# Broadcasting the first RMSNorm gain on-chip through TensorE and PSUM, with filler transposes at kernel start

A Trainium2 kernel in raw Bass, reviewed for correctness before it was run.

## The reference

~~~python
import jax, jax.numpy as jnp
from jax import lax
import numpy as np
D_MODEL = 1024
BATCH = 1
SEQ = 1024
DEPTH = 1
DEC_BATCH = 1
DEC_SEQ = 32
PAST_LEN = 128
CHUNK = 64
D_MIX = D_MODEL
HEAD_DIM = 64
ATTN_WIDTH = D_MIX // 2
N_HEADS = ATTN_WIDTH // HEAD_DIM
N_KV_HEADS = 2
GQA_REP = N_HEADS // N_KV_HEADS
WINDOW = 128
WIN_CHUNKS = WINDOW // CHUNK
WIN_KEEP = WINDOW
ATTN_SCALE = HEAD_DIM ** -0.5
NEG_BIG = -1e30
GMLP_WIDTH = D_MIX - ATTN_WIDTH
GMLP_CHUNK = 128
GMLP_GROUPS = 4
GMLP_GROUP_DIM = GMLP_WIDTH // GMLP_GROUPS
Q_COLS = N_HEADS * HEAD_DIM
KV_COLS = N_KV_HEADS * HEAD_DIM
IN_COLS = Q_COLS + 2 * KV_COLS + 2 * GMLP_WIDTH
SPLITS = (Q_COLS, Q_COLS + KV_COLS, Q_COLS + 2 * KV_COLS, Q_COLS + 2 * KV_COLS + GMLP_WIDTH)
D_FF = -(-8 * D_MODEL // (3 * 256)) * 256
kernel_name = "hybrid_swa_sink_gmlp_streaming_step"
def rms_norm(x, g, eps=1e-6):
    xf = x.astype(jnp.float32)
    y = xf * lax.rsqrt(jnp.mean(xf * xf, axis=-1, keepdims=True) + eps)
    return (y * g.astype(jnp.float32)).astype(x.dtype)
def group_layer_norm(x, g, b, eps=1e-5):
    xs = x.reshape(x.shape[:-1] + (GMLP_GROUPS, GMLP_GROUP_DIM)).astype(jnp.float32)
    mu = jnp.mean(xs, axis=-1, keepdims=True)
    var = jnp.mean(jnp.square(xs - mu), axis=-1, keepdims=True)
    y = (xs - mu) * lax.rsqrt(var + eps)
    y = y * g.reshape(GMLP_GROUPS, GMLP_GROUP_DIM).astype(jnp.float32) + b.reshape(GMLP_GROUPS, GMLP_GROUP_DIM).astype(jnp.float32)
    return y.astype(x.dtype)
def project(h, w_in):
    z = h @ w_in
    q, k, v, u, g = jnp.split(z, SPLITS, axis=-1)
    lead = h.shape[:-1]
    q = q.reshape(lead + (N_KV_HEADS, GQA_REP, HEAD_DIM))
    k = k.reshape(lead + (N_KV_HEADS, HEAD_DIM))
    v = v.reshape(lead + (N_KV_HEADS, HEAD_DIM))
    return q, k, v, u, g
def sink_probs(scores, mask, sinks):
    s = sinks.astype(jnp.float32).reshape(N_KV_HEADS, GQA_REP, 1, 1)
    scores = jnp.where(mask, scores, NEG_BIG)
    m = jnp.maximum(jnp.max(scores, axis=-1, keepdims=True), s)
    p = jnp.exp(scores - m)
    return p / (jnp.sum(p, axis=-1, keepdims=True) + jnp.exp(s - m))
def window_attention_prompt(q, k, v, sinks):
    B, T = q.shape[0], q.shape[1]
    nc = T // CHUNK
    qc = q.reshape(B, nc, CHUNK, N_KV_HEADS, GQA_REP, HEAD_DIM).astype(jnp.float32)
    kc = k.reshape(B, nc, CHUNK, N_KV_HEADS, HEAD_DIM)
    vc = v.reshape(B, nc, CHUNK, N_KV_HEADS, HEAD_DIM)
    def band(x):
        parts = [jnp.pad(x, ((0, 0), (j, 0), (0, 0), (0, 0), (0, 0)))[:, :nc] for j in range(WIN_CHUNKS - 1, -1, -1)]
        return jnp.concatenate(parts, axis=2)
    kb, vb = band(kc), band(vc)
    shift = jnp.repeat(jnp.arange(WIN_CHUNKS - 1, -1, -1), CHUNK)
    valid = jnp.arange(nc)[:, None] >= shift[None, :]
    mask = valid[None, :, None, None, None, :]
    scores = jnp.einsum('bnqkrd,bnskd->bnkrqs', qc, kb.astype(jnp.float32)) * ATTN_SCALE
    probs = sink_probs(scores, mask, sinks)
    out = jnp.einsum('bnkrqs,bnskd->bnqkrd', probs.astype(v.dtype), vb)
    return out.reshape(B, T, ATTN_WIDTH)
def window_attention_sample(q, k, v, cache_k, cache_v, sinks):
    S = q.shape[1]
    keys = jnp.concatenate([cache_k.astype(k.dtype), k], axis=1)
    vals = jnp.concatenate([cache_v.astype(v.dtype), v], axis=1)
    key_pos = jnp.concatenate([PAST_LEN - WIN_KEEP + jnp.arange(WIN_KEEP), PAST_LEN + jnp.arange(S)])
    q_pos = PAST_LEN + jnp.arange(S)
    dchunk = (q_pos // CHUNK)[:, None] - (key_pos // CHUNK)[None, :]
    mask = (dchunk >= 0) & (dchunk < WIN_CHUNKS)
    scores = jnp.einsum('bqkrd,bskd->bkrqs', q.astype(jnp.float32), keys.astype(jnp.float32)) * ATTN_SCALE
    probs = sink_probs(scores, mask, sinks)
    out = jnp.einsum('bkrqs,bskd->bqkrd', probs.astype(vals.dtype), vals)
    return out.reshape(q.shape[0], S, ATTN_WIDTH), keys[:, -WIN_KEEP:], vals[:, -WIN_KEEP:]
def gmlp_prompt(u, g, ln_g, ln_b, w_sp, b_sp):
    B, T = u.shape[0], u.shape[1]
    vn = group_layer_norm(jax.nn.gelu(g, approximate=False), ln_g, ln_b)
    vb = vn.reshape(B, T // GMLP_CHUNK, GMLP_CHUNK, GMLP_GROUPS, GMLP_GROUP_DIM)
    mix = jnp.einsum('gts,bnsgc->bntgc', jnp.tril(w_sp), vb) + b_sp.T[:, :, None]
    gate = mix.reshape(B, T, GMLP_GROUPS, GMLP_GROUP_DIM)
    ua = jax.nn.gelu(u, approximate=False).reshape(B, T, GMLP_GROUPS, GMLP_GROUP_DIM)
    return (ua * gate).reshape(B, T, GMLP_WIDTH)
def gmlp_sample(u, g, ln_g, ln_b, w_sp, b_sp):
    DB, S = u.shape[0], u.shape[1]
    vn = group_layer_norm(jax.nn.gelu(g, approximate=False), ln_g, ln_b)
    mix = jnp.einsum('gts,bsgc->btgc', jnp.tril(w_sp)[:, :S, :S], vn) + b_sp.T[:S, :, None]
    ua = jax.nn.gelu(u, approximate=False).reshape(DB, S, GMLP_GROUPS, GMLP_GROUP_DIM)
    return (ua * mix).reshape(DB, S, GMLP_WIDTH), vn.reshape(DB, S, GMLP_WIDTH)
def swiglu(h, w_gate, w_up, w_down):
    return (jax.nn.silu(h @ w_gate) * (h @ w_up)) @ w_down
def setup_inputs(seed: int = 0) -> dict:
    key = jax.random.key(seed)
    ks = jax.random.split(key, 20)
    f32 = jnp.float32
    nrm = lambda k, shape, s: (jax.random.normal(k, shape, f32) * s)
    return {
        "x_prompt": nrm(ks[0], (BATCH, SEQ, D_MODEL), 1.0),
        "x_sample": nrm(ks[1], (DEC_BATCH, DEC_SEQ, D_MODEL), 1.0),
        "cache_attn_k": nrm(ks[2], (DEPTH, DEC_BATCH, WIN_KEEP, N_KV_HEADS, HEAD_DIM), 1.0),
        "cache_attn_v": nrm(ks[3], (DEPTH, DEC_BATCH, WIN_KEEP, N_KV_HEADS, HEAD_DIM), 1.0),
        "g_mix": 1.0 + nrm(ks[4], (DEPTH, D_MODEL), 0.05),
        "w_in": nrm(ks[5], (DEPTH, D_MODEL, IN_COLS), D_MODEL ** -0.5),
        "attn_sinks": nrm(ks[6], (DEPTH, N_HEADS), 0.5),
        "gmlp_ln_g": 1.0 + nrm(ks[7], (DEPTH, GMLP_WIDTH), 0.05),
        "gmlp_ln_b": nrm(ks[8], (DEPTH, GMLP_WIDTH), 0.02),
        "gmlp_w_spatial": nrm(ks[9], (DEPTH, GMLP_GROUPS, GMLP_CHUNK, GMLP_CHUNK), GMLP_CHUNK ** -0.5),
        "gmlp_b_spatial": 1.0 + nrm(ks[10], (DEPTH, GMLP_GROUPS, GMLP_CHUNK), 0.1),
        "w_out": nrm(ks[11], (DEPTH, D_MIX, D_MODEL), D_MIX ** -0.5),
        "g_ffn": 1.0 + nrm(ks[12], (DEPTH, D_MODEL), 0.05),
        "w_gate": nrm(ks[13], (DEPTH, D_MODEL, D_FF), D_MODEL ** -0.5),
        "w_up": nrm(ks[14], (DEPTH, D_MODEL, D_FF), D_MODEL ** -0.5),
        "w_down": nrm(ks[15], (DEPTH, D_FF, D_MODEL), D_FF ** -0.5),
        "g_final": 1.0 + nrm(ks[16], (D_MODEL,), 0.05),
    }
def reference(x_prompt, x_sample, cache_attn_k, cache_attn_v, g_mix, w_in, attn_sinks, gmlp_ln_g, gmlp_ln_b,
              gmlp_w_spatial, gmlp_b_spatial, w_out, g_ffn, w_gate, w_up, w_down, g_final):
    yp, ys = x_prompt, x_sample
    kp_list, vp_list, ks_list, vs_list, gs_list = [], [], [], [], []
    for l in range(DEPTH):
        hp = rms_norm(yp, g_mix[l])
        q, k, v, u, g = project(hp, w_in[l])
        a = window_attention_prompt(q, k, v, attn_sinks[l])
        m = gmlp_prompt(u, g, gmlp_ln_g[l], gmlp_ln_b[l], gmlp_w_spatial[l], gmlp_b_spatial[l])
        yp = yp + jnp.concatenate([a, m], axis=-1) @ w_out[l]
        kp_list.append(k[:, -WIN_KEEP:])
        vp_list.append(v[:, -WIN_KEEP:])
        hs = rms_norm(ys, g_mix[l])
        q, k, v, u, g = project(hs, w_in[l])
        a, k_buf, v_buf = window_attention_sample(q, k, v, cache_attn_k[l], cache_attn_v[l], attn_sinks[l])
        m, g_rows = gmlp_sample(u, g, gmlp_ln_g[l], gmlp_ln_b[l], gmlp_w_spatial[l], gmlp_b_spatial[l])
        ys = ys + jnp.concatenate([a, m], axis=-1) @ w_out[l]
        ks_list.append(k_buf)
        vs_list.append(v_buf)
        gs_list.append(g_rows)
        yp = yp + swiglu(rms_norm(yp, g_ffn[l]), w_gate[l], w_up[l], w_down[l])
        ys = ys + swiglu(rms_norm(ys, g_ffn[l]), w_gate[l], w_up[l], w_down[l])
    y_prompt = rms_norm(yp, g_final)
    y_sample = rms_norm(ys, g_final)
    state_attn_k_prompt = jnp.stack(kp_list)
    state_attn_v_prompt = jnp.stack(vp_list)
    state_attn_k_sample = jnp.stack(ks_list)
    state_attn_v_sample = jnp.stack(vs_list)
    state_gmlp_v_sample = jnp.stack(gs_list)
    return (y_prompt, y_sample, state_attn_k_prompt, state_attn_v_prompt, state_attn_k_sample, state_attn_v_sample, state_gmlp_v_sample)
_drawn_inputs = setup_inputs
def setup_inputs(seed=0):
    import zlib
    import numpy as np
    out = dict(_drawn_inputs(seed))
    spreads = {}
    factors = {'attn_sinks': 8.0, 'gmlp_ln_b': 2.955}
    for name, (base, spread) in spreads.items():
        noise = np.random.default_rng([zlib.crc32(name.encode()), seed]).standard_normal(out[name].shape)
        drawn = base * np.exp(spread * noise) if base else spread * noise
        out[name] = __import__('jax').numpy.asarray(drawn.astype(out[name].dtype))
    for name, factor in factors.items():
        out[name] = (out[name] * factor).astype(out[name].dtype)
    return out
~~~

## The kernel before

This version passed the check below.

Parts that the change does not touch are left out, as marked.

~~~python
from contextlib import ExitStack
import concourse.bass as bass
from concourse import mybir
F32 = mybir.dt.float32
F32R = mybir.dt.float32r
ALU = mybir.AluOpType
ACT = mybir.ActivationFunctionType
AX_X = mybir.AxisListType.X
P = 128
D = 1024
SEQ, DEC = 1024, 32
TOK = SEQ + DEC
ROWS = SEQ // P + 1
SAMPLE = ROWS - 1
BLOCKS = 3
BLK_ROWS = 3
BLK_W = [384, 384, 288]
KT = D // P
DH = 64
N_HEADS = 8
PAIRS = 4
GROUPS = 4
Q0, K0, V0, U0, G0 = 0, 512, 640, 768, 1280
SCALE = DH ** -0.5
NEG_BIG = -1e30
D_FF = 2816
STEPS = D_FF // P
CHUNKS = STEPS // 2
PRODUCTS = 7
# ... lines 30 to 32 left out
X_OF = {P1: X_B11, P6: X_T2, P5: X_T1, P7: X_T3, P2: X_B21, P3: X_B22, P4: X_T4}
KH = KT // 2
HALF = 2 * P
BANK_1, BANK_6, BANK_A, BANK_B = [2, 4], [3, 5], [0, 6], [1, 7]
OUT_ORDER = [0, 1, 2, 3, 4, 5, 6, 8, 7]
STAGES = 7
STAGE_PRODUCT = [P1, P2, P6, P5, P3, P7, P4]
F_B11, F_B21, F_T2, F_T1, F_B22, F_T3, F_T4 = range(STAGES)
PLAIN_OF = {F_B11: (0, 0), F_B21: (1, 0), F_B22: (1, 1)}
T_OF = {F_T1: 0, F_T2: 1, F_T3: 2, F_T4: 3}
A_A11, A_S2, A_S1, A_S4, A_S3, A_A12, A_A22 = range(STAGES)
A_OF = {P1: A_A11, P2: A_A12, P6: A_S2, P5: A_S1, P3: A_S4, P7: A_S3, P4: A_A22}
TILES = 4
GROUP = 2
GROUP_PAIRS = [2, 2, 2, 2, 2, 1]
GROUPS_A_FORM = len(GROUP_PAIRS)
RING = 8
STAGED_FORMS = 3
DOWN_A, DOWN_B = [5, 4, 3, 2], [0, 1, 6, 7]
SAMPLE_BANK = DOWN_B[3]
QUARTERS = [slice(DEC * x, DEC * x + DEC) for x in range(4)]
SAMPLE_RUN = -(-STEPS // 4)
SAMPLE_TURNS = {(0, 3): 2, (0, 5): 2, (1, 1): 2, (1, 2): 2, (1, 3): 2, (1, 4): 1,
                (3, 0): 2, (3, 2): 2, (3, 4): 2, (4, 0): 2, (4, 2): 2, (4, 3): 1}
EARLY_SLOTS, LATE_SLOTS = 4, 2
RAW_LOADS = {(1, 2): range(4, 6), (1, 5): range(6, 8), (2, 1): range(8, 10), (2, 3): range(10, 11),
# ... lines 59 to 65 left out
PIECES = 4
LAST_ORDER = [0, 2, 4, 6, 8, 1, 3, 5, 7]
LAST_TILE = LAST_ORDER[-1]
PROJ = [("v", 0), ("g", 0), ("g", 1), ("g", 2), ("g", 3), ("u", 0), ("u", 1),
        ("k", 0), ("q", 0), ("q", 1), ("q", 2), ("q", 3), ("u", 2), ("u", 3)]
LATE_U = 12
PROJ_BLOCKS = [(0, 0), (1, 0), (0, 1), (1, 1), (0, 2), (1, 2)] + [
    (t, b) for t in range(2, len(PROJ)) for b in range(BLOCKS)]
N_PROJ = len(PROJ)
N_BLOCKS = len(PROJ_BLOCKS)
ATTN_BLOCK = PROJ_BLOCKS.index((PROJ.index(("q", 1)), 0))
# ... lines 77 to 80 left out
STAGE = 3
UNIT_WOUT = N_PROJ
UNIT_FFN = UNIT_WOUT + KT
UNITS = 5 * PAIRS
# ... lines 85 to 132 left out
SCHEDULE = make_schedule()
STAGED = [item[1] for item in SCHEDULE if item[0] == "split"]
PLACE = {unit: n for n, unit in enumerate(STAGED)}
# ... lines 136 to 144 left out
SIDE = {}
# ... lines 146 to 148 left out
N_SIDE = len(SIDE)
# ... lines 150 to 171 left out
def build(nc, a, o):
    x_rows = [a["x_prompt"][0, P * i:P * i + P, :] for i in range(SAMPLE)] + [a["x_sample"][0]]
    y_rows = [o["y_prompt"][0, P * i:P * i + P, :] for i in range(SAMPLE)] + [o["y_sample"][0]]
    with ExitStack() as ctx:
        def sb(name, shape, dt=F32):
            return ctx.enter_context(nc.sbuf_tensor(name, shape, dt))
        def sem(name):
            return ctx.enter_context(nc.semaphore(name))
        WORK = 15616
# ... lines 181 to 185 left out
        h_late = sb("h_late", [P, 2, KT, BLK_W[2]], F32R)
        h_first = sb("h_first", [P, 2, KT, BLK_W[0]], F32R)
        h_mid = sb("h_mid", [P, 2, KT, BLK_W[1]], F32R)
        h_blocks = [h_first, h_mid, h_late]
        wbuf_at = -(-nc.sbuf_base // 32) * 32
        wbuf = sb("wbuf", [P, KT * 2 * D], F32R)
        stage_at = -(-nc.sbuf_base // 32) * 32
        stage = sb("stage", [P, STAGE, D])
        gain = sb("gain", [P, D])
        wsp_at = -(-nc.sbuf_base // 32) * 32
        wsp_t = sb("wsp_t", [P, GROUPS, P])
        bsp = sb("bsp", [P, GROUPS, P])
        ident = sb("ident", [P, P])
        neg_half = sb("neg_half", [P, 9])
        neg_row = sb("neg_row", [1, DH])
        one_row = sb("one_row", [1, DH])
        sumsq = sb("sumsq", [P, 3 * ROWS])
        meansq = sb("meansq", [P, 3 * ROWS])
        rstd = sb("rstd", [P, 3 * ROWS])
        last_sq = sb("last_sq", [P, 2])
        last_mean = sb("last_mean", [P, 1])
        ln_st = sb("ln_st", [P, ROWS, 6])
        ln_mv = sb("ln_mv", [P, ROWS, 2])
        ln_var = sb("ln_var", [P, ROWS])
        ln_rstd = sb("ln_rstd", [P, ROWS])
        sink8 = sb("sink8", [P, N_HEADS])
        sink = sb("sink", [P, PAIRS, 2, 2])
        nsink = sb("nsink", [P, PAIRS, 2, 2])
        smx = sb("smx", [P, 4, 4])
        nmax = sb("nmax", [P, 4, 4])
        sink_in = sb("sink_in", [P, 4, 4])
# ... lines 217 to 236 left out
        w_hl = wbuf[:, :].rearrange("p (s h c) -> p s h c", s=KT, h=2)
        def place(name, shape, at, dt=F32):
            return nc.alloc_sbuf_tensor_at(name, shape, dt, offset=at)
        sample_cat = place("sample_cat", [P, KT, 2, DEC], trans_at, F32R)
# ... lines 241 to 278 left out
        y_scratch = nc.dram_tensor("y_scratch", [TOK, D], F32)
        act_scratch = nc.dram_tensor("act_scratch", [CHUNKS * STAGES, P, 512], F32)
        t_scratch = nc.dram_tensor("t_scratch", [4 * CHUNKS, P, 512], F32)
        sample_scratch = nc.dram_tensor("sample_scratch", [DEC, D_FF], F32)
        def y_row(i):
            return y_ring[i % 2][row_parts(OUT_ORDER[i]), :]
        def y_acc_row(i):
            return y_sample[:, :] if i == SAMPLE else [y_even, y_odd][i % 2][:, i // 2, :]
        def h_tile(i):
            c0 = P * (i % BLK_ROWS)
            return h_blocks[i // BLK_ROWS][:, :, :, c0:c0 + (P if i != SAMPLE else DEC)]
        def form_columns(i):
            return i // 4, slice(P * (i // 2 % 2), P * (i // 2 % 2) + P)
        ps = ctx.enter_context(nc.psum_tensor("ps", [P, 8, 512], F32))
        x_landed = [sem(f"x_landed{i}") for i in range(4)]
        y_landed = [sem(f"y_landed{i}") for i in range(2)]
        y_spilled = [sem(f"y_spilled{i}") for i in range(2)]
        stage_landed = [sem(f"stage_landed{i}") for i in range(STAGE)]
        gain_landed = sem("gain_landed")
        wsp_landed = sem("wsp_landed")
        small_landed = sem("small_landed")
        sink_landed = sem("sink_landed")
        cache_landed = sem("cache_landed")
        states_out = sem("states_out")
        v_state_out = sem("v_state_out")
        k_state_out = sem("k_state_out")
        g_state_out = [sem(f"g_state_out{i}") for i in range(2)]
        y_out = sem("y_out")
        last_squared = sem("last_squared")
        last_begun = sem("last_begun")
        last_scaled = sem("last_scaled")
        pool_consts = sem("pool_consts")
        tril_ready = sem("tril_ready")
        sumsq_ready = sem("sumsq_ready")
        meansq_ready = sem("meansq_ready")
# ... lines 314 to 463 left out
        def _(sp):
# ... lines 465 to 487 left out
                            c0 = Q0 + DH * (j + 4 * h)
                            sp.dma_start(d3[:, :, DH * h:DH * h + DH],
                                         w_in[:, :, c0:c0 + DH]).then_inc(landed, 16)
                    else:
                        c0 = {"k": K0, "v": V0, "u": U0, "g": G0}[kind] + P * j
                        columns(dst, landed, w_in, c0)
                else:
                    k = n - UNIT_WOUT
                    for h in range(2):
                        r0 = DH * (k + 4 * h) if k < PAIRS else P * k + DH * h
                        sp.dma_start(dst[DH * h:DH * h + DH, :], w_out[r0:r0 + DH, :]).then_inc(landed, 16)
            def load_rows(i):
                if i >= 4:
                    sp.wait_ge(xn_ready, i - 3)
                sp.dma_start(xin[row_parts(i), i % 4, :], x_rows[i]).then_inc(x_landed[i % 4], 16)
            load_rows(0)
            sp.dma_start(gain[:, :], a["g_mix"][0].partition_broadcast(P)).then_inc(gain_landed, 16)
            load_rows(1)
            load_rows(2)
            load_unit(0)
            load_rows(3)
            load_unit(1)
            sp.dma_start(wsp, a["gmlp_w_spatial"][0].rearrange("g t s -> t g s")).then_inc(wsp_landed, 16)
            load_rows(4)
            load_rows(5)
            load_unit(2)
            load_rows(6)
            load_rows(7)
            load_rows(8)
            sp.dma_start(ln_g, a["gmlp_ln_g"][0].partition_broadcast(P)).then_inc(small_landed, 16)
            sp.dma_start(ln_b, a["gmlp_ln_b"][0].partition_broadcast(P)).then_inc(small_landed, 16)
            sp.dma_start(bsp[:, :, :], a["gmlp_b_spatial"][0].partition_broadcast(P)).then_inc(small_landed, 16)
            sp.dma_start(kc_nat, a["cache_attn_k"][0, 0, DH:P].rearrange("t h d -> t (h d)")).then_inc(cache_landed, 16)
            sp.dma_start(v_sample[DEC:DEC + DH, :],
                         a["cache_attn_v"][0, 0, DH:P].rearrange("t h d -> t (h d)")).then_inc(cache_landed, 16)
            load_unit(3)
            sp.dma_start(sink8[:, :], a["attn_sinks"][0].partition_broadcast(P)).then_inc(sink_landed, 16)
            sp.wait_ge(xn_ready, ROWS)
            sp.dma_start(gain[:, :], a["g_ffn"][0].partition_broadcast(P)).then_inc(gain_landed, 16)
            for name, cache in (("state_attn_k_sample", "cache_attn_k"), ("state_attn_v_sample", "cache_attn_v")):
                sp.dma_start(o[name][0, 0, 0:P - DEC], a[cache][0, 0, DEC:P]).then_inc(states_out, 16)
            g_state_after = {8: 0, 9: 1, 10: 2, 12: 3}
            for n in range(4, UNIT_FFN):
                load_unit(STAGED[n])
                if n == 7:
                    sp.wait_ge(side_freed, SIDE[("turn", "v", 0, 2)] + 1)
                    sp.dma_start(o["state_attn_v_prompt"][0, 0].rearrange("t h d -> t (h d)"),
                                 v_nat[:, 7, :]).then_inc(v_state_out, 16)
# ... lines 536 to 542 left out
                if n == 16:
                    sp.wait_ge(side_freed, SIDE[("turn", "k", 0, 0)] + 1)
                    sp.dma_start(o["state_attn_k_prompt"][0, 0].rearrange("t h d -> t (h d)"),
                                 k_state[:, 0, :]).then_inc(k_state_out, 16)
# ... lines 547 to 576 left out
            sp.wait_ge(xn_ready, 2 * ROWS)
            sp.dma_start(gain[:, :], a["g_final"].partition_broadcast(P)).then_inc(gain_landed, 16)
            def store_step(c, q):
                sp.wait_ge(hidden_ready, 2 * c + (q + 2))
# ... lines 581 to 736 left out
        def _(pool):
            nc.gpsimd.memset(ident[:, :], 0.0).then_inc(pool_consts, 1)
            nc.gpsimd.memset(neg_half[:, :], -0.5).then_inc(pool_consts, 1)
            nc.gpsimd.memset(neg_row[:, :], NEG_BIG).then_inc(pool_consts, 1)
            nc.gpsimd.memset(one_row[:, :], 1.0).then_inc(pool_consts, 1)
            nc.gpsimd.memset(ln_mv[:, :, :], 1.0).then_inc(pool_consts, 1)
            pool.wait_ge(pool_consts, 5)
            nc.gpsimd.affine_select(out=ident[:, :], in_=ident[:, :], compare_op=ALU.not_equal, fill=1.0,
                                    base=0, pattern=[[-1, P]], channel_multiplier=1).then_inc(pool_consts, 1)
            def root(r):
                rows = row_parts(tile_of(r))
# ... lines 748 to 753 left out
                nc.gpsimd.tensor_scalar(meansq[rows, col], sumsq[rows, col], 1.0 / D, 1e-6,
                                        ALU.mult, ALU.add).then_inc(meansq_ready, 1)
                pool.wait_ge(meansq_ready, r + 1)
                nc.gpsimd.tensor_tensor(rstd[rows, col], meansq[rows, col], neg_half[rows, 0:1],
                                        ALU.pow).then_inc(rstd_ready, 1)
            for item in SCHEDULE:
# ... lines 760 to 769 left out
                if item[0] == "turn" and item[1] == "g":
# ... lines 771 to 776 left out
                    nc.gpsimd.tensor_scalar(ln_var[:, :], ln_mv[:, :, 1], 1e-5, 1.0,
                                            ALU.add, ALU.mult).then_inc(ln_var_ready, 1)
                    pool.wait_ge(ln_var_ready, g + 1)
                    nc.gpsimd.tensor_tensor(ln_rstd[:, :], ln_var[:, :], neg_half[:, :],
# ... lines 781 to 881 left out
        def _(pe):
            mm, turn = nc.tensor.matmul, nc.tensor.transpose
            def three_passes(out, w_pair, x_pair, first, last, onto=False):
                (wh, wl), (xh, xl) = w_pair, x_pair
                mm(out, wh, xh, start=first, stop=False, skip_group_check=onto)
                mm(out, wh, xl, start=False, stop=False, skip_group_check=onto)
                return mm(out, wl, xh, start=False, stop=last, skip_group_check=onto)
            def row_products(i, x_pair, x_both, w, b, first, last):
                for h in range(2):
                    w_hi, w_lo = [w[:, p, 512 * h:512 * h + 512] for p in range(2)]
                    if i != SAMPLE:
                        x_hi, x_lo = x_pair
                        t = three_passes(ps[:, b + h, :], (x_hi, x_lo), (w_hi, w_lo), first, last)
                    else:
                        out = ps[0:2 * DEC, b + h, :]
                        mm(out, x_both, w_hi, start=first, stop=False)
                        t = mm(out, x_both, w_lo, start=False, stop=last)
                return t
            def norm_back(r):
                i = tile_of(r)
                rows, n = row_parts(i), (P if i != SAMPLE else DEC)
                pe.wait_ge(xn_ready, r + 1)
                if r == 0:
                    pe.wait_ge(pool_consts, 6)
                if 2 <= r < ROWS:
                    pe.wait_ge(lo_ready, r - 1)
                if r == ROWS:
                    pe.wait_ge(attn_ready, UNITS)
                if r >= ROWS + 2:
                    pe.wait_ge(plain_lo, r - ROWS - 1)
                    if (r - ROWS) % 2 == 1:
                        pe.wait_ge(t_2_ready, (r - ROWS) // 2)
                out = turned_pair(r)
                src = xn[rows, i % 2, :] if r < ROWS else xn_ffn[rows, :]
                for k in range(KT):
                    t = turn(out[:, k, 0:n], src[:, P * k:P * k + P], ident[rows, rows])
                t.then_inc(turned, 1)
            def proj_block(n, half):
                t, b = PROJ_BLOCKS[n]
                if half != 1:
                    if b == 0:
                        pe.wait_ge(split_lo, PLACE[t] + 1)
                    if t < 2:
                        pe.wait_ge(lo_ready, 3 * (b + 1))
                    if n >= 4:
                        pe.wait_ge(proj_evac, bank_blocks_before(n))
                hi, lo = unit_parts(t)
                width = BLK_W[b]
                for k in (range(KT) if half is None else range(4 * half, 4 * half + 4)):
                    w = [x[:, P * k:P * k + P] for x in (hi, lo)]
                    last = three_passes(ps[:, proj_bank(n), 0:width], w,
                                        (h_blocks[b][:, 0, k, :], h_blocks[b][:, 1, k, :]), k == 0, k == KT - 1)
                if half != 0:
                    last.then_inc(proj_done, 1)
            def side_bank(item):
                m = SIDE[item]
# ... lines 938 to 942 left out
            def consts():
# ... lines 944 to 949 left out
                pe.wait_ge(cache_landed, 32)
                turn(out[:, 0:DH], kc_nat, ident[0:DH, 0:DH]).then_inc(side_done, 1)
            def turn_tile(kind, j):
                if kind == "k":
                    pe.wait_ge(proj_evac, last_block(PROJ.index(("k", 0))))
                    out = side_bank(("turn", "k", 0, 0))
                    turn(out[:, 0:P], k_t[:, row_tokens(7)], ident[:, :])
                    turn(out[0:DEC, P:2 * P], k_t[:, row_tokens(SAMPLE)], ident[:, :]).then_inc(side_done, 1)
                    return
                t_in = PROJ.index((kind, j))
# ... lines 960 to 977 left out
            def scores(u):
# ... lines 979 to 983 left out
                if u >= 2:
                    pe.wait_ge(exp_done, u - 1)
                for x, i in enumerate(rows):
                    for h in range(2):
                        out, at = ps[:, 2 + 2 * (u % 2) + h, :], x * P
                        hp = slice(DH * h, DH * h + DH)
                        if i == SAMPLE:
                            q = cat[hp, j, SEQ:TOK]
                            mm(out[0:DEC, at:at + DEC], q, k_t[hp, SEQ:TOK], start=True, stop=True)
                            last = mm(out[0:DEC, at + DEC:at + DEC + DH], q, kc_t[hp, :], start=True, stop=True)
                            continue
                        even, odd = P * i, P * i + DH
                        q = cat[hp, j, even:even + DH]
                        mm(out[0:DH, at:at + DH], q, k_t[hp, even:even + DH], start=True, stop=True)
                        if i == 0:
                            mm(out[0:DH, at + DH:at + P], neg_row[:, :], one_row[:, :], start=True, stop=True)
                        else:
                            mm(out[0:DH, at + DH:at + P], q, k_t[hp, even - DH:even], start=True, stop=True)
                        last = mm(out[DH:P, at:at + P], cat[hp, j, odd:odd + DH], k_t[hp, even:even + P],
                                  start=True, stop=True)
                last.then_inc(scores_done, 1)
            def turn_probs(u):
                j, rows = unit_of(u)
                pe.wait_ge(probs_ready, u + 1)
                if u >= 1:
                    pe.wait_ge(probs_t_ready, u)
                for x, i in enumerate(rows):
                    for h in range(2):
                        at = (2 * h + x) * P
                        if i == SAMPLE:
                            t = turn(ps[0:DEC + DH, 6, at:at + DEC], probs[0:DEC, u % 3, 2 * h, 0:DEC + DH],
                                     ident[0:DEC, 0:DEC])
                        else:
                            t = turn(ps[:, 6, at:at + P], probs[:, u % 3, 2 * h + x, :], ident[:, :])
# ... lines 1018 to 1050 left out
                if r >= 2:
                    pe.wait_ge(y_added, r - 1)
                pe.wait_ge(cat_lo, i + 1)
                if i == SAMPLE:
                    pe.wait_ge(sample_ready, 1)
                for k in range(KT):
                    if r == 0:
                        pe.wait_ge(split_lo, PLACE[UNIT_WOUT + k] + 1)
                    x = h_tile(i)
                    last = row_products(i, (x[:, 0, k, :], x[:, 1, k, :]),
                                        sample_cat[:, k, :, :].rearrange("p h t -> p (h t)"), w_hl[:, k, :, :],
                                        2 * (r % 2), k == 0, k == KT - 1)
                    if r == ROWS - 1 and k < KT - 1:
                        last.then_inc(wout_unit_done, 1)
                last.then_inc(wout_done, 1)
            for item in SCHEDULE:
                kind = item[0]
                if kind == "back":
                    norm_back(item[1])
                elif kind == "block":
                    proj_block(item[1], item[2])
                elif kind == "consts":
                    consts()
                elif kind == "turn":
                    turn_tile(item[1], item[2])
                elif kind == "mix":
                    mix(item[1])
                elif kind == "tick":
                    tick(item[1])
            for i in range(ROWS):
                out_proj(i)
# ... lines 1082 to 1143 left out
            for j in range(2):
# ... lines 1145 to 1148 left out
                if j == 0:
                    sample_pair(0)
            def ffn_step(c, q, more=True):
                for p in range(PRODUCTS):
                    product(c, q, p)
# ... lines 1154 to 1233 left out
        def _(act):
# ... lines 1235 to 1249 left out
                        act.wait_ge(resid_used, i // 2 + 1)
                        act.wait_ge(c12_added, i // 2 + 1)
                    else:
                        act.wait_ge(resid_used, TILES + i // 2 + 1)
                        act.wait_ge(c21_added, i // 2 + 1)
                    src = y_acc_row(i)
                if r == ROWS:
                    act.wait_ge(cat_lo, ROWS)
                if 2 <= r < ROWS:
                    act.wait_ge(turned, r - 1)
                if ROWS < r < 2 * ROWS:
                    act.wait_ge(turned, r)
                dst = xn[rows, i % 2, :] if r < ROWS else xn_ffn[rows, :] if r < 2 * ROWS else squares(r)
                nc.scalar.activation(dst, src, ACT.Square,
                                     accum_out=sumsq[rows, r:r + 1]).then_inc(sumsq_ready, 1)
            def norm_back(r):
                i = r % ROWS
                n = P if i != SAMPLE else DEC
                act.wait_ge(turned, r + 1)
                nc.scalar.copy(h_tile(i)[:, 0, :, :], turned_pair(r)[:, :, 0:n]).then_inc(hi_ready, 1)
            def split(n):
                unit_landed(act, n)
                if 2 <= n < N_PROJ:
                    act.wait_ge(proj_done, last_block(n - 2))
                if n == UNIT_WOUT + 6:
                    act.wait_ge(proj_done, last_block(N_PROJ - 2))
                if n == UNIT_WOUT + 7:
                    act.wait_ge(proj_done, last_block(N_PROJ - 1))
                nc.scalar.copy(unit_parts(n)[0], unit_stage(n)).then_inc(split_hi, 1)
            def evacuate(n):
                t, b = PROJ_BLOCKS[n]
# ... lines 1281 to 1284 left out
                if kind in "vgu" and b == 0 and trans_user_before(t) is not None:
# ... lines 1286 to 1289 left out
                    else:
                        act.wait_ge(side_done, SIDE[("turn", bk, bj, 2)] + 1)
                if kind == "k":
                    out = nc.scalar.copy(k_t[:, cols], src)
# ... lines 1294 to 1316 left out
                    for x in range(tiles):
                        e = nc.scalar.activation(prob(u)[:, h, x, :], score(u)[:, h, x, :], ACT.Exp,
                                                 bias=stat(nmax, u)[:, h, x:x + 1], scale=SCALE,
                                                 accum_out=stat(psums, u)[:, h, x:x + 1])
                e.then_inc(exp_done, 1)
            def split_cat(i):
                b = i // BLK_ROWS
                act.wait_ge(proj_done, N_BLOCKS - BLOCKS + b + 1)
                act.wait_ge(m_ready, GROUPS * BLOCKS - BLOCKS + b + 1)
                act.wait_ge(attn_ready, UNITS - 5 + i // 2 + 1)
                nc.scalar.copy(h_tile(i)[:, 0, :, :], cat[:, :, row_tokens(i)]).then_inc(cat_hi, 1)
            for item in SCHEDULE:
                kind = item[0]
                if kind == "front":
                    norm_front(item[1])
                elif kind == "back":
                    norm_back(item[1])
                elif kind == "split":
                    split(item[1])
                elif kind == "evac":
                    evacuate(item[1])
                elif kind == "late":
                    late_gelu()
                elif kind == "tick":
                    tick(item[1])
                elif kind == "cat":
                    split_cat(item[1])
                    if item[1] == SAMPLE:
                        act.wait_ge(cat_lo, ROWS)
                        nc.scalar.copy(sample_cat[:, :, :, :].rearrange("p k h t -> p h k t"),
                                       h_tile(SAMPLE)).then_inc(sample_ready, 1)
            def turned_tile(i):
# ... lines 1349 to 1351 left out
            def plain_forms(v):
# ... lines 1353 to 1360 left out
                else:
                    nc.scalar.copy(xf[j][:, X_B22, 0, :, cols], src[:, KH:KT, :]).then_inc(plain_hi, 1)
            def keep_blocks(v):
                src = turned_tile(v)
# ... lines 1365 to 1368 left out
                if v % 2 == 0:
                    nc.scalar.copy(xa[:, :, :], src).then_inc(xa_ready, 1)
                else:
                    nc.scalar.copy(xb[:, :, :], src[:, 0:KH, :]).then_inc(xb_ready, 1)
            def keep_sample():
                act.wait_ge(wout_done, ROWS - 1)
                nc.scalar.copy(x_sample[:, :, :], turned_tile(SAMPLE)[:, :, 0:DEC]).then_inc(x_sample_ready, 1)
            def hi_12(p):
                j, cols = form_columns(2 * p)
                act.wait_ge(t_2_ready, p + 1)
                nc.scalar.copy(xf[j][:, X_T1:X_T2 + 1, 0, :, cols], t_12[:, :, :, :]).then_inc(t_12_hi, 1)
            def hi_34(p):
                j, cols = form_columns(2 * p)
                src = t_34_last if p == 3 else t_34
                act.wait_ge(t_34_ready, p + 1)
                if p >= 2:
                    act.wait_ge(wout_done, ROWS)
                nc.scalar.copy(xf[j][:, X_T3:X_T4 + 1, 0, :, cols], src[:, :, :, :]).then_inc(t_34_hi, 1)
            def weight_hi(c, q, n):
                s = 2 * c + q
# ... lines 1389 to 1399 left out
                else:
                    act.wait_ge(product_done, product_count(s - 1, n))
                nc.scalar.copy(wf[:, n, 0, :, :], src).then_inc(w_form_hi, 1)
            def copy_p1(s, q, j=1):
                act.wait_ge(product_done, product_count(s, P1, j))
                if not first_step(s):
                    act.wait_ge(c22_ready, s + 1)
                cols, b = step_columns(s, j), BANK_1[bank_set(s, q, j)]
                nc.scalar.copy(pu[:, cols], ps[:, b, 0:cols.stop - cols.start]).then_inc(p1_copied, 1)
            def copy_p57(s, q, j=1):
                act.wait_ge(product_done, product_count(s, P7, j))
# ... lines 1411 to 1503 left out
            def down_weight_hi(k):
# ... lines 1505 to 1512 left out
                if k == RING - 2:
                    act.wait_ge(act_sums_ready, 6 * CHUNKS)
                    act.wait_ge(c22_ready, STEPS + 1)
                    act.wait_ge(hidden_out[0], 16 * CHUNKS)
                nc.scalar.copy(w_dn[k % RING][:, 0, 0:pairs, :], wd_in[k % STAGED_FORMS][:, 0:pairs, :]).then_inc(w_dn_hi, 1)
            def act_hi(k):
                pairs = GROUP_PAIRS[k % GROUPS_A_FORM]
# ... lines 1520 to 1525 left out
                if k == RING - 1:
                    act.wait_ge(act_sums_ready, 6 * CHUNKS)
                    act.wait_ge(hidden_out[1], 16 * CHUNKS)
                nc.scalar.copy(x_dn[k % RING][:, 0, 0:pairs, :], xd_in[k % STAGED_FORMS][:, 0:pairs, :]).then_inc(x_dn_hi, 1)
            def form_hi(n, g):
                down_weight_hi(GROUPS_A_FORM * n + g)
                act_hi(GROUPS_A_FORM * n + g)
            def copy_out(n, t):
# ... lines 1534 to 1536 left out
                if (n, t) == (0, 0):
                    act.wait_ge(c22_ready, STEPS + 1)
                    for x in range(2):
                        act.wait_ge(t_stored[x], 32 * CHUNKS)
                nc.scalar.copy(dst, ps[:, DOWN_A[t], :]).then_inc(copied, 1)
            def keep_sample_rows():
                act.wait_ge(sample_turned, 1)
# ... lines 1544 to 1585 left out
        @block.vector
        def _(dve):
            def low(out, x, hi):
                return nc.vector.tensor_tensor(out, x, hi.bitcast(F32), ALU.subtract)
            nc.vector.memset(v_even[DH:P, 0, :], 0.0).then_inc(v_even_zero, 1)
            def sinks():
                dve.wait_ge(sink_landed, 16)
                by_pair = sink8[:, :].rearrange("p (h j) -> p j h", h=2)
                for x in range(2):
                    nc.vector.tensor_copy(sink[:, :, :, x], by_pair).then_inc(sinks_ready, 1)
                    nc.vector.tensor_scalar(nsink[:, :, :, x], by_pair, -1.0, None, ALU.mult).then_inc(sinks_ready, 1)
            def norm_front(r):
                i = tile_of(r)
                rows = row_parts(i)
                src = xin[rows, i % 4, :] if r < ROWS else y_row(r - ROWS) if r < 2 * ROWS else y_acc_row(i)
                if r % ROWS == 0:
                    dve.wait_ge(gain_landed, 16 * (r // ROWS + 1))
                dve.wait_ge(rstd_ready, r + 1)
                dst = xn[rows, i % 2, :] if r < ROWS else xn_ffn[rows, :] if r < 2 * ROWS else src
                nc.vector.scalar_tensor_tensor(out=dst, in0=src, scalar=rstd[rows, r:r + 1],
                                               in1=gain[rows, :], op0=ALU.mult,
                                               op1=ALU.mult).then_inc(xn_ready, 1)
            def norm_back(r):
                i = r % ROWS
                n = P if i != SAMPLE else DEC
                dve.wait_ge(hi_ready, r + 1)
                h = h_tile(i)
                low(h[:, 1, :, :], turned_pair(r)[:, :, 0:n], h[:, 0, :, :]).then_inc(lo_ready, 1)
            def split(n):
                dve.wait_ge(split_hi, PLACE[n] + 1)
                hi, lo = unit_parts(n)
                low(lo, unit_stage(n), hi).then_inc(split_lo, 1)
            def side(item):
                m = SIDE[item]
                dve.wait_ge(side_done, m + 1)
                return ps[:, 4 + m % 4, :]
# ... lines 1622 to 1626 left out
            def turn_tile(kind, g):
# ... lines 1628 to 1646 left out
                if g == 0:
                    dve.wait_ge(small_landed, 48)
                    dve.wait_ge(pool_consts, 6)
                if g >= 2:
                    dve.wait_ge(g_state_out[g % 2], 16)
                for sub in range(3):
# ... lines 1653 to 1660 left out
                    for x, i in enumerate(rows):
                        dve.wait_ge(ln_aggr, ROWS * g + i + 1)
                        nc.vector.scalar_tensor_tensor(
                            out=vn[0:n, g % 2, i, :], in0=src[0:n, P * x:P * x + P],
                            scalar=ln_mv[0:n, i, 0:1], in1=ln_g[0:n, P * g:P * g + P],
                            op0=ALU.subtract, op1=ALU.mult).then_inc(side_freed if i == rows[-1] else ln_centred, 1)
            def affine(g):
                dve.wait_ge(ln_rstd_ready, g + 1)
                dve.wait_ge(side_freed, SIDE[("turn", "g", g, 2)] + 1)
                for i in range(ROWS):
                    n = P if i != SAMPLE else DEC
                    nc.vector.scalar_tensor_tensor(
                        out=vn[0:n, g % 2, i, :], in0=vn[0:n, g % 2, i, :], scalar=ln_rstd[0:n, i:i + 1],
                        in1=ln_b[0:n, P * g:P * g + P], op0=ALU.mult, op1=ALU.add).then_inc(vn_ready, 1)
            def mix(g):
                for sub in range(3):
# ... lines 1677 to 1685 left out
            def gate_u(t, b):
# ... lines 1687 to 1689 left out
                nc.vector.tensor_tensor(cat[:, PAIRS + g, cols], trans[:, t % 2, cols], cat[:, PAIRS + g, cols],
                                        ALU.mult).then_inc(m_ready, 1)
            def evacuated(n):
                t, b = PROJ_BLOCKS[n]
# ... lines 1694 to 1713 left out
            def normalise(u):
# ... lines 1715 to 1721 left out
                nc.vector.tensor_tensor(prob(u), prob(u),
                                        stat(rden, u).unsqueeze(3).to_broadcast([n, 2, tiles, keys]),
                                        ALU.mult).then_inc(probs_ready, 1)
            def probs_out(u):
                j, n, tiles, keys = unit_shape(u)
# ... lines 1727 to 1864 left out
            def hidden(s, q, j=1):
# ... lines 1866 to 1869 left out
                nc.vector.tensor_tensor(cc[q][:, 2:4, cols], cc[q][:, 2:4, cols], cc[q][:, 0:2, cols],
                                        ALU.mult).then_inc(hidden_ready, 1)
            def other_quarters(c):
                y = sample_gu[:, :, :, :].rearrange("p q h t -> p (q h t)")
# ... lines 1874 to 1878 left out
            def hidden_sample(c):
# ... lines 1880 to 1882 left out
                nc.vector.tensor_tensor(sample_h[:, :, :], sample_gu[:, :, 0, :], sample_gu[:, :, 1, :],
                                        ALU.mult).then_inc(sample_hidden, 1)
            for i in range(ROWS):
                if i == ROWS - 1:
# ... lines 1887 to 2016 left out
            nc.vector.tensor_scalar(last_mean[:, :], last_sq[:, 1:2], 1.0 / D, 1e-6,
                                    ALU.mult, ALU.add).then_inc(last_begun, 1)
            nc.vector.tensor_tensor(y[:, 512:D], y[:, 512:D], gain[:, 512:D], ALU.mult).then_inc(last_begun, 1)
            add_tile(STAGES - 1, TILES - 1)
            dve.wait_ge(meansq_ready, r)
            dve.wait_ge(last_begun, 2)
            dve.wait_ge(last_squared, 2)
            nc.vector.scalar_tensor_tensor(out=meansq[:, r:r + 1], in0=last_sq[:, 0:1], scalar=1.0 / D,
                                           in1=last_mean[:, :], op0=ALU.mult, op1=ALU.add).then_inc(meansq_ready, 1)
            dve.wait_ge(rstd_ready, r + 1)
            nc.vector.scalar_tensor_tensor(out=y[:, 0:512], in0=y[:, 0:512], scalar=rstd[:, r:r + 1],
                                           in1=gain[:, 0:512], op0=ALU.mult, op1=ALU.mult).then_inc(xn_ready, 1)
_OUTS = [("y_prompt", (1, SEQ, D)), ("y_sample", (1, DEC, D)),
         ("state_attn_k_prompt", (1, 1, P, 2, DH)), ("state_attn_v_prompt", (1, 1, P, 2, DH)),
         ("state_attn_k_sample", (1, 1, P, 2, DH)), ("state_attn_v_sample", (1, 1, P, 2, DH)),
         ("state_gmlp_v_sample", (1, 1, DEC, GROUPS * P))]
def kernel(**inputs):
# ... lines 2034 to 2038 left out
    for name, value in inputs.items():
        arr = _np.ascontiguousarray(value)
        arrays[f"in_{name}"] = arr
        ins[name] = nc.dram_tensor(f"in_{name}", arr.shape, mybir.dt.from_np(arr.dtype), kind="ExternalInput").ap()
    for name, shape in _OUTS:
        outs[name] = nc.dram_tensor(f"out_{name}", shape, F32, kind="ExternalOutput").ap()
# ... lines 2045 to 2048 left out
~~~

## The change

The first normalisation should not wait for a 128-partition broadcast DMA of `g_mix`. Only one 4 KiB row is now loaded, ahead of the token rows, and TensorE spreads it over 128 partitions with a ones-column matmul into PSUM banks 2 and 3. VectorE takes the gain for tile 0 straight from PSUM, while ScalarE copies it into `gain` for the later tiles. Dummy transposes of the identity keep TensorE busy before the first real transposes and projections.

~~~diff
--- before.py
+++ after.py
@@ -197,9 +197,9 @@
         bsp = sb("bsp", [P, GROUPS, P])
         ident = sb("ident", [P, P])
         neg_half = sb("neg_half", [P, 9])
         neg_row = sb("neg_row", [1, DH])
-        one_row = sb("one_row", [1, DH])
+        one_row = sb("one_row", [1, P])
         sumsq = sb("sumsq", [P, 3 * ROWS])
         meansq = sb("meansq", [P, 3 * ROWS])
         rstd = sb("rstd", [P, 3 * ROWS])
         last_sq = sb("last_sq", [P, 2])
@@ -294,8 +294,10 @@
         y_landed = [sem(f"y_landed{i}") for i in range(2)]
         y_spilled = [sem(f"y_spilled{i}") for i in range(2)]
         stage_landed = [sem(f"stage_landed{i}") for i in range(STAGE)]
         gain_landed = sem("gain_landed")
+        gain_spread = sem("gain_spread")
+        gain_kept = sem("gain_kept")
         wsp_landed = sem("wsp_landed")
         small_landed = sem("small_landed")
         sink_landed = sem("sink_landed")
         cache_landed = sem("cache_landed")
@@ -499,10 +501,10 @@
             def load_rows(i):
                 if i >= 4:
                     sp.wait_ge(xn_ready, i - 3)
                 sp.dma_start(xin[row_parts(i), i % 4, :], x_rows[i]).then_inc(x_landed[i % 4], 16)
+            sp.dma_start(gain[0:1, :], a["g_mix"][0:1, :]).then_inc(gain_landed, 16)
             load_rows(0)
-            sp.dma_start(gain[:, :], a["g_mix"][0].partition_broadcast(P)).then_inc(gain_landed, 16)
             load_rows(1)
             load_rows(2)
             load_unit(0)
             load_rows(3)
@@ -896,14 +898,23 @@
                         out = ps[0:2 * DEC, b + h, :]
                         mm(out, x_both, w_hi, start=first, stop=False)
                         t = mm(out, x_both, w_lo, start=False, stop=last)
                 return t
+            def spread_gain():
+                pe.wait_ge(pool_consts, 6)
+                pe.wait_ge(gain_landed, 16)
+                for h in range(2):
+                    t = mm(ps[:, 2 + h, :], one_row[:, :], gain[0:1, 512 * h:512 * h + 512], start=True, stop=True)
+                t.then_inc(gain_spread, 1)
+            def idle_turns(n):
+                for _ in range(n):
+                    turn(ps[:, 1, 0:P], ident[:, :], ident[:, :])
             def norm_back(r):
                 i = tile_of(r)
                 rows, n = row_parts(i), (P if i != SAMPLE else DEC)
+                if r < 3:
+                    idle_turns([14, 8, 8][r])
                 pe.wait_ge(xn_ready, r + 1)
-                if r == 0:
-                    pe.wait_ge(pool_consts, 6)
                 if 2 <= r < ROWS:
                     pe.wait_ge(lo_ready, r - 1)
                 if r == ROWS:
                     pe.wait_ge(attn_ready, UNITS)
@@ -918,8 +929,12 @@
                 t.then_inc(turned, 1)
             def proj_block(n, half):
                 t, b = PROJ_BLOCKS[n]
                 if half != 1:
+                    if n == 0:
+                        idle_turns(6)
+                    if n == 2:
+                        pe.wait_ge(gain_kept, 1)
                     if b == 0:
                         pe.wait_ge(split_lo, PLACE[t] + 1)
                     if t < 2:
                         pe.wait_ge(lo_ready, 3 * (b + 1))
@@ -995,9 +1010,9 @@
                         even, odd = P * i, P * i + DH
                         q = cat[hp, j, even:even + DH]
                         mm(out[0:DH, at:at + DH], q, k_t[hp, even:even + DH], start=True, stop=True)
                         if i == 0:
-                            mm(out[0:DH, at + DH:at + P], neg_row[:, :], one_row[:, :], start=True, stop=True)
+                            mm(out[0:DH, at + DH:at + P], neg_row[:, :], one_row[:, 0:DH], start=True, stop=True)
                         else:
                             mm(out[0:DH, at + DH:at + P], q, k_t[hp, even - DH:even], start=True, stop=True)
                         last = mm(out[DH:P, at:at + P], cat[hp, j, odd:odd + DH], k_t[hp, even:even + P],
                                   start=True, stop=True)
@@ -1062,8 +1077,9 @@
                                         2 * (r % 2), k == 0, k == KT - 1)
                     if r == ROWS - 1 and k < KT - 1:
                         last.then_inc(wout_unit_done, 1)
                 last.then_inc(wout_done, 1)
+            spread_gain()
             for item in SCHEDULE:
                 kind = item[0]
                 if kind == "back":
                     norm_back(item[1])
@@ -1261,8 +1277,11 @@
                     act.wait_ge(turned, r)
                 dst = xn[rows, i % 2, :] if r < ROWS else xn_ffn[rows, :] if r < 2 * ROWS else squares(r)
                 nc.scalar.activation(dst, src, ACT.Square,
                                      accum_out=sumsq[rows, r:r + 1]).then_inc(sumsq_ready, 1)
+            def keep_gain():
+                act.wait_ge(gain_spread, 1)
+                nc.scalar.copy(gain[:, :], ps[:, 2:4, :].rearrange("p b c -> p (b c)")).then_inc(gain_kept, 1)
             def norm_back(r):
                 i = r % ROWS
                 n = P if i != SAMPLE else DEC
                 act.wait_ge(turned, r + 1)
@@ -1328,8 +1347,10 @@
             for item in SCHEDULE:
                 kind = item[0]
                 if kind == "front":
                     norm_front(item[1])
+                    if item[1] == 1:
+                        keep_gain()
                 elif kind == "back":
                     norm_back(item[1])
                 elif kind == "split":
                     split(item[1])
@@ -1597,14 +1618,20 @@
             def norm_front(r):
                 i = tile_of(r)
                 rows = row_parts(i)
                 src = xin[rows, i % 4, :] if r < ROWS else y_row(r - ROWS) if r < 2 * ROWS else y_acc_row(i)
-                if r % ROWS == 0:
+                g = gain[rows, :]
+                if r == 0:
+                    dve.wait_ge(gain_spread, 1)
+                    g = ps[:, 2:4, :].rearrange("p b c -> p (b c)")
+                elif r == 1:
+                    dve.wait_ge(gain_kept, 1)
+                elif r % ROWS == 0:
                     dve.wait_ge(gain_landed, 16 * (r // ROWS + 1))
                 dve.wait_ge(rstd_ready, r + 1)
                 dst = xn[rows, i % 2, :] if r < ROWS else xn_ffn[rows, :] if r < 2 * ROWS else src
                 nc.vector.scalar_tensor_tensor(out=dst, in0=src, scalar=rstd[rows, r:r + 1],
-                                               in1=gain[rows, :], op0=ALU.mult,
+                                               in1=g, op0=ALU.mult,
                                                op1=ALU.mult).then_inc(xn_ready, 1)
             def norm_back(r):
                 i = r % ROWS
                 n = P if i != SAMPLE else DEC
~~~

## The check

The check is the build for the chip, then a run in the instruction-level simulator with its race detector on. The run must end, and the outputs must be finite and agree with the reference within bounds. The ways it can end:

A. it passes
B. a data race: two accesses to the same memory (SBUF, PSUM or DRAM) that nothing orders, a PSUM bank conflict among them
C. a semaphore race: a wait that different increments can meet, or an increment or clear that is not ordered with a wait and can change what the wait sees
D. deadlock or hang: instructions wait on each other for ever, whether the build finds the cycle, the simulator stops, or the run times out
E. NaN or inf turns up in an output or on the way
F. wrong values: finite, but they differ from the reference by more than the check allows
G. a read of memory that was never written or still holds another tile's data, or an access out of bounds
H. the build refuses the kernel: no space, an operand or instruction that the hardware rules do not allow, or a check of the builder such as low-precision accumulation
I. the chip stops the program with an error

## The review, before the run

**Least trusted: banks 2 and 3 have two readers.** After `gain_spread`, VectorE reads both banks in `norm_front(0)` through `g = ps[:, 2:4, :]...`. ScalarE reads the same banks in `keep_gain`.
- Both wait only on `gain_spread`, and neither waits for the other.
- VectorE also needs `rstd_ready` ≥ 1, which follows ScalarE's first Square and two Pool operations. ScalarE reaches `keep_gain` after its second Square.
- Each pass over 1024 elements takes about 1 µs. The second Square may also wait for a 512 KiB row load of about 1.5 µs. The tail of VectorE's read can therefore overlap the start of ScalarE's copy.
- The bytes are safe because both accesses are reads. The Trainium skill's PSUM page says that ScalarE and VectorE reads of one bank and quadrant collide on silicon. The outcome depends on whether the race detector counts read against read. No line orders the pair, so this suspicion stays open.

**Write after read on banks 2 and 3.** The next writers should be projection blocks 2 and 3. Only `n >= 4` waits for a bank to be evacuated, so the first four blocks have distinct banks, which fits banks 0 to 3.
- `if n == 2: pe.wait_ge(gain_kept, 1)` covers ScalarE's read.
- VectorE's read is covered by `pe.wait_ge(xn_ready, r + 1)` in `norm_back(0)`, earlier on the same queue.
- The transposes appear to use banks 4 to 7, since the side work uses `4 + m % 4`. The bank helpers are not shown.

**Bank 1, filler transposes.** Nothing reads the result. All of them precede block 1, because block 0 needs `lo_ready` ≥ 3, hence backs 0 to 2. The writes are in order on one engine. `ident` is ready because `spread_gain` runs first and waits for `pool_consts` ≥ 6.

**`gain` in SBUF.**
- The DMA writes row 0, and TensorE waits for `gain_landed` ≥ 16 before reading it.
- ScalarE overwrites all rows only after `gain_spread`, so TensorE's read is done.
- VectorE no longer reads SBUF `gain` at r = 0. At r = 1 it waits for `gain_kept`, and later rows follow in program order.
- The `g_ffn` load waits for `xn_ready` ≥ 9, which implies that both the copy and its readers are finished.

**Counts.** `gain_landed` still rises 16, 32, 48. The waits at r = 9 and r = 18 ask for 32 and 48. The second DMA is issued only after the first has been observed through TensorE and VectorE. `gain_spread` and `gain_kept` each rise once and are waited at 1.

**Deadlock.** TensorE needs only the DMA and Pool constants. ScalarE's `front(0)` and `front(1)` need row loads. `keep_gain` needs TensorE's prefix, and VectorE row 1 needs `keep_gain`. TensorE's `norm_back(0)` needs only row 0. There is no cycle.

**Shapes and values.** The stationary operand `one_row[:, :]` is [1, 128] and the moving operand is [1, 512]. Each output fills one 2 KiB bank. The Pool memset covers the enlarged row, and the score mask now slices `one_row[:, 0:DH]`. The VectorE instruction has one PSUM tensor input. K is 1 and the weight is 1.0, so the fp32 result is the gain itself.

**Space.** `one_row` grows by 256 bytes per partition and two semaphores are added. The declared buffers are large and some are hidden, so a small risk of overflow remains.

A 0.50, B 0.37, C 0.01, D 0.02, E 0.01, F 0.02, G 0.02, H 0.04, I 0.01

Forecast: A

## The result

The version failed with a data race.

~~~text
PsumBankConflict: PSUM bank conflict (core 0): DVE READ(ps) and the earlier Activation READ(ps) both use PSUM bank 2, partitions 0-31, and nothing orders them: the earlier instruction is Activation instruction #3 and engine DVE is only synchronized with Activation instructions through #1. Two engines may not access one 2048-byte PSUM bank within the same 32-partition quadrant at the same time, reads included and whether or not their bytes overlap (here partitions 0-127 on Activation and 0-127 on DVE): the bank is one single-ported RAM per partition and the hardware does not arbitrate. On trn2 the NEFF runs to completion and NRT reports TRAINIUM_NC_ERROR_TYPE_PSUM_COLLISION (NRT_EXEC_COMPLETED_WITH_ERR, code 1004), a colliding read can return corrupted data and a colliding Activation or DVE write is mostly dropped; measured for every pairing of a PE write, an Activation read or write and a DVE read or write in one block, clean across quadrants and across banks. Order the two with a semaphore wait, or put them on different banks. (neuron-cc's scheduler fences such pairs, in a pass concourse does not run; Tile serializes the accesses to each PSUM bank.)
Prior Instruction I-5562 : ACT TensorCopy wait:S[gain_spread]>=1 out=[dt.float32@gain_set:[[1024, 128], [1, 1024]]] in=[dt.float32@ps_set+1024:[[4096, 128], [1, 1024]]]  update:S[gain_kept]++1
Current Instruction I-6650 : DVE TensorScalarPtr wait:S[rstd_ready]>=1 out=[dt.float32@work_set:[[15616, 128], [1, 1024]]] in=[dt.float32@work_set+4224:[[15616, 128], [1, 1024]], dt.float32@rstd_set:[[27, 128], [1, 1]], dt.float32@ps_set+1024:[[4096, 128], [1, 1024]]] op0=AluOpType.mult reverse0=False op1=AluOpType.mult reverse1=False apply_transpose=False is_tensor_scalar_addr=False is_scalar_tensor_tensor=True is_tensor_tensor_scan=False negate_second_output=False  update:S[xn_ready]++1
~~~

## The repair

A later version passed the same check. Against the failing version:

~~~diff
--- before.py
+++ after.py
@@ -1273,19 +1273,19 @@
                     act.wait_ge(cat_lo, ROWS)
                 if 2 <= r < ROWS:
                     act.wait_ge(turned, r - 1)
                 if ROWS < r < 2 * ROWS:
                     act.wait_ge(turned, r)
                 dst = xn[rows, i % 2, :] if r < ROWS else xn_ffn[rows, :] if r < 2 * ROWS else squares(r)
                 nc.scalar.activation(dst, src, ACT.Square,
                                      accum_out=sumsq[rows, r:r + 1]).then_inc(sumsq_ready, 1)
             def keep_gain():
-                act.wait_ge(gain_spread, 1)
+                act.wait_ge(xn_ready, 3)
                 nc.scalar.copy(gain[:, :], ps[:, 2:4, :].rearrange("p b c -> p (b c)")).then_inc(gain_kept, 1)
             def norm_back(r):
                 i = r % ROWS
                 n = P if i != SAMPLE else DEC
                 act.wait_ge(turned, r + 1)
                 nc.scalar.copy(h_tile(i)[:, 0, :, :], turned_pair(r)[:, :, 0:n]).then_inc(hi_ready, 1)
             def split(n):
                 unit_landed(act, n)
                 if 2 <= n < N_PROJ:
@@ -1342,22 +1342,22 @@
                 b = i // BLK_ROWS
                 act.wait_ge(proj_done, N_BLOCKS - BLOCKS + b + 1)
                 act.wait_ge(m_ready, GROUPS * BLOCKS - BLOCKS + b + 1)
                 act.wait_ge(attn_ready, UNITS - 5 + i // 2 + 1)
                 nc.scalar.copy(h_tile(i)[:, 0, :, :], cat[:, :, row_tokens(i)]).then_inc(cat_hi, 1)
             for item in SCHEDULE:
                 kind = item[0]
                 if kind == "front":
                     norm_front(item[1])
+                elif kind == "back":
+                    norm_back(item[1])
                     if item[1] == 1:
                         keep_gain()
-                elif kind == "back":
-                    norm_back(item[1])
                 elif kind == "split":
                     split(item[1])
                 elif kind == "evac":
                     evacuate(item[1])
                 elif kind == "late":
                     late_gelu()
                 elif kind == "tick":
                     tick(item[1])
                 elif kind == "cat":
@@ -1616,20 +1616,21 @@
                     nc.vector.tensor_copy(sink[:, :, :, x], by_pair).then_inc(sinks_ready, 1)
                     nc.vector.tensor_scalar(nsink[:, :, :, x], by_pair, -1.0, None, ALU.mult).then_inc(sinks_ready, 1)
             def norm_front(r):
                 i = tile_of(r)
                 rows = row_parts(i)
                 src = xin[rows, i % 4, :] if r < ROWS else y_row(r - ROWS) if r < 2 * ROWS else y_acc_row(i)
                 g = gain[rows, :]
                 if r == 0:
                     dve.wait_ge(gain_spread, 1)
+                if r < 3:
                     g = ps[:, 2:4, :].rearrange("p b c -> p (b c)")
-                elif r == 1:
+                elif r == 3:
                     dve.wait_ge(gain_kept, 1)
                 elif r % ROWS == 0:
                     dve.wait_ge(gain_landed, 16 * (r // ROWS + 1))
                 dve.wait_ge(rstd_ready, r + 1)
                 dst = xn[rows, i % 2, :] if r < ROWS else xn_ffn[rows, :] if r < 2 * ROWS else src
                 nc.vector.scalar_tensor_tensor(out=dst, in0=src, scalar=rstd[rows, r:r + 1],
                                                in1=g, op0=ALU.mult,
                                                op1=ALU.mult).then_inc(xn_ready, 1)
             def norm_back(r):
~~~

## Which parts matter

Each of these was run through the same check:

- only the part of the repair at lines 1282 to 1282 (from `act.wait_ge(gain_spread, 1)`) of the failing version: deadlocked ("DeadlockException: Deadlock detected! / simulate(): machine quiescent with 41 timeline(s) still parked — deadlock: /   core 0 I-121: parked on SemWait { wait: SyncWait { sync_type: semaphore, id: 132, ant_name: Some("xn_ready"), wait_mode: sem_ge_imm, wait_value: Some(2), wait_reg: None }, receive_overhead_ns: 0 }")
- only the part of the repair at lines 1351 to 1354 (from `if item[1] == 1:`) of the failing version: deadlocked ("DeadlockException: Deadlock detected! / simulate(): machine quiescent with 41 timeline(s) still parked — deadlock: /   core 0 I-121: parked on SemWait { wait: SyncWait { sync_type: semaphore, id: 132, ant_name: Some("xn_ready"), wait_mode: sem_ge_imm, wait_value: Some(2), wait_reg: None }, receive_overhead_ns: 0 }")
- only the part of the repair at lines 1625 to 1626 (from `g = ps[:, 2:4, :].rearrange("p b c -> p (b c)")`) of the failing version: failed with a data race, as before
- the repair without its part at lines 1282 to 1282 (from `act.wait_ge(gain_spread, 1)`) of the failing version: failed with a data race, as before
- the repair without its part at lines 1351 to 1354 (from `if item[1] == 1:`) of the failing version: deadlocked ("DeadlockException: Deadlock detected! / simulate(): machine quiescent with 13 timeline(s) still parked — deadlock: /   core 0 I-125: parked on SemWait { wait: SyncWait { sync_type: semaphore, id: 132, ant_name: Some("xn_ready"), wait_mode: sem_ge_imm, wait_value: Some(3), wait_reg: None }, receive_overhead_ns: 0 }")
- the repair without its part at lines 1625 to 1626 (from `g = ps[:, 2:4, :].rearrange("p b c -> p (b c)")`) of the failing version: deadlocked ("DeadlockException: Deadlock detected! / simulate(): machine quiescent with 41 timeline(s) still parked — deadlock: /   core 0 I-121: parked on SemWait { wait: SyncWait { sync_type: semaphore, id: 132, ant_name: Some("xn_ready"), wait_mode: sem_ge_imm, wait_value: Some(2), wait_reg: None }, receive_overhead_ns: 0 }")

## Why

**Fault.** The change gives PSUM banks 2 and 3 two readers on different engines. `spread_gain` writes them on TensorE and increments `gain_spread`.

- VectorE: `norm_front(0)` waits with `dve.wait_ge(gain_spread, 1)`, then with `dve.wait_ge(rstd_ready, r + 1)`, and reads `ps[:, 2:4, :]` as `in1`.
- ScalarE: `keep_gain`, called after `norm_front(1)`, waits with `act.wait_ge(gain_spread, 1)` and copies the same two banks into `gain`.

Both are ordered after the matmuls, but not with each other.

**The message.** The VectorE instruction waits for `rstd_ready` >= 1, so r + 1 = 1 and r = 0. Its input `ps_set+1024` starts 1024 fp32 elements in, at bank 2, since a bank holds 512. The ScalarE instruction waits on `gain_spread` and updates `gain_kept`, so it is the copy in `keep_gain`.

VectorE's knowledge of ScalarE comes through `rstd_ready`, which Pool derives from the first Square. That fits "only synchronized with Activation instructions through #1"; the copy is #3. The opposite direction has nothing either: `keep_gain` waits on no VectorE semaphore. VectorE's `gain_kept` wait comes at r = 1, after the read at r = 0.

**Repair.** It has three parts, and each run without one of them failed.

- Lines 1625 to 1626: tiles 0, 1 and 2 read the gain from PSUM, and the `gain_kept` wait moves to r = 3. Alone, this still raced. Without it, the rest deadlocked. In code order, `norm_front(1)` on VectorE waits for `gain_kept` before it increments `xn_ready`, while ScalarE waits for `xn_ready` >= 3 before the copy that increments `gain_kept`. `xn_ready` stops at 1, so the printed wait for 2 is never met.
- Line 1282: `act.wait_ge(xn_ready, 3)` puts the copy after all three VectorE reads, because each read's instruction increments `xn_ready`. This is the ordering edge. Without it, the run raced. The pair is not printed there. By the code, `norm_back(1)` already orders ScalarE after tiles 0 and 1 (through `turned` >= 2 and `xn_ready` >= 2), so tile 2's read is the likely one. Alone, it deadlocked in the cycle above.
- Lines 1351 to 1354: `keep_gain` moves from after `norm_front(1)` to after `norm_back(1)`. Without this, ScalarE stops in `keep_gain` for `xn_ready` >= 3. VectorE's third increment needs `rstd_ready` >= 3, and so the Square of `norm_front(2)`, which apparently stands after `keep_gain` on ScalarE. The run stuck on a wait for 3. Alone, the move deadlocked: ScalarE's `norm_back(1)`, now before the copy, waits for `turned` >= 2; TensorE's `norm_back(1)` waits for `xn_ready` >= 2; VectorE's `norm_front(1)` waits for `gain_kept`.

The repair is a cure: afterwards VectorE reads of the banks, the copy, and the writes of block 2 onward (`pe.wait_ge(gain_kept, 1)`) form one chain. The filler transposes, the wider `one_row` and the gain matmuls are unchanged by it.

A smaller repair may exist: keep the old places and make `keep_gain` wait for `xn_ready` >= 1, which needs, of ScalarE's work, only the first Square, already issued (not run).

**Not settled.** The schedule is not printed, so the exact neighbours of these trips are inferred. The deadlock messages do not name the parked engine.

## On a chip

Yes, it could do harm. The Trainium skill's PSUM page reports ScalarE-read against VectorE-read on one bank and quadrant raising `PSUM_COLLISION` with status 1004 and mostly returning wrong data, and the tool message names the same error and says that a colliding read can return corrupted data. Whether these two reads would overlap in time on a chip was not run; nothing in the code prevents it.

## The review in hindsight

The review named the cause: banks 2 and 3, two readers, both waiting on `gain_spread`, no line ordering them. It nevertheless chose A at 0.50 over B at 0.37.

The step that went wrong is "The bytes are safe because both accesses are reads." The same bullet then cites the rule that reads collide, and that rule includes wrong data for colliding readers, so the values read were not safe. The review also let "The outcome depends on whether the race detector counts read against read" stand as an open question, although it had a chip rule against the pair and no ordering line for it. That should have decided the forecast.

The time estimate was not needed, and it had VectorE's read running first, while the message names the ScalarE copy as the earlier instruction. The waits show the gap before any run: `act.wait_ge(gain_spread, 1)` on one side, and `gain_spread` plus `rstd_ready` >= 1 on the other, which reaches no further than the first Square.

The checks of `gain`, the counts and the later bank writers named nothing that failed in the run.

## What to carry to other kernels

When a change lets two engines consume the same PSUM bank, look for a semaphore from one reader to the other; a shared wait on the producer does not order them, and the Trainium skill counts reads against reads as collisions. When adding that wait, trace what the waiting engine still has to issue for the semaphore to rise. Here the wait for `xn_ready` >= 3 in the old place, or with the old `gain_kept` wait, deadlocked.
